# A change to a kernel

A Trainium2 kernel in raw Bass. Each change is traced through the code before it is run; then its result is given, and at the end why.

## The inputs

From the reference program:

~~~python
D_MODEL = 1024
BATCH = 1
SEQ = 2048
DEPTH = 2
CONV_WIDTH = 512
CONV_K = 3
POOL_WINDOWS = (2, 4, 8, 16)
POOL_WIDTH = 512
POOL_GROUP = POOL_WIDTH // len(POOL_WINDOWS)
EVEN_SIZES = (CONV_WIDTH, CONV_WIDTH, CONV_WIDTH, CONV_WIDTH, POOL_WIDTH, POOL_WIDTH)
EVEN_IN = sum(EVEN_SIZES)
EVEN_OUT = CONV_WIDTH + POOL_WIDTH
ATT_HEADS = 8
ATT_KV_HEADS = 2
ATT_HEAD_DIM = 64
ATT_WIDTH = ATT_HEADS * ATT_HEAD_DIM
ATT_KV_WIDTH = ATT_KV_HEADS * ATT_HEAD_DIM
WINDOW = 128
BLOCK = 128
MLSTM_HEADS = 4
MLSTM_QK_DIM = 64
MLSTM_V_DIM = 128
MLSTM_QK_WIDTH = MLSTM_HEADS * MLSTM_QK_DIM
MLSTM_WIDTH = MLSTM_HEADS * MLSTM_V_DIM
CHUNK = 64
ODD_SIZES = (ATT_WIDTH, ATT_KV_WIDTH, ATT_KV_WIDTH, ATT_WIDTH,
             MLSTM_QK_WIDTH, MLSTM_QK_WIDTH, MLSTM_WIDTH, MLSTM_HEADS, MLSTM_HEADS,
             MLSTM_WIDTH, MLSTM_WIDTH)
ODD_IN = sum(ODD_SIZES)
ODD_OUT = ATT_WIDTH + MLSTM_WIDTH
N_EVEN = (DEPTH + 1) // 2
N_ODD = DEPTH // 2
RMS_EPS = 1e-6
def setup_inputs(seed: int = 0) -> dict:
    key = jax.random.key(seed)
    ks = jax.random.split(key, 16)
    nrm = jax.random.normal
    D = D_MODEL
    return {
        "x": nrm(ks[0], (BATCH, SEQ, D), jnp.float32),
        "even_norm": 1.0 + 0.02 * nrm(ks[1], (N_EVEN, D), jnp.float32),
        "even_w_in": nrm(ks[2], (N_EVEN, D, EVEN_IN), jnp.float32) * D ** -0.5,
        "even_conv_w": nrm(ks[3], (N_EVEN, CONV_K, CONV_WIDTH), jnp.float32) * CONV_K ** -0.5,
        "even_pool_w": nrm(ks[4], (N_EVEN, len(POOL_WINDOWS), POOL_GROUP, POOL_GROUP), jnp.float32) * POOL_GROUP ** -0.5,
        "even_pool_scale": 1.0 + 0.02 * nrm(ks[5], (N_EVEN, POOL_WIDTH), jnp.float32),
        "even_w_out": nrm(ks[6], (N_EVEN, EVEN_OUT, D), jnp.float32) * EVEN_OUT ** -0.5,
        "odd_norm": 1.0 + 0.02 * nrm(ks[7], (N_ODD, D), jnp.float32),
        "odd_w_in": nrm(ks[8], (N_ODD, D, ODD_IN), jnp.float32) * D ** -0.5,
        "odd_i_bias": 0.1 * nrm(ks[9], (N_ODD, MLSTM_HEADS), jnp.float32),
        "odd_f_bias": 3.0 + 0.1 * nrm(ks[10], (N_ODD, MLSTM_HEADS), jnp.float32),
        "odd_sinks": 0.1 * nrm(ks[11], (N_ODD, ATT_HEADS), jnp.float32),
        "odd_w_out": nrm(ks[12], (N_ODD, ODD_OUT, D), jnp.float32) * ODD_OUT ** -0.5,
        "final_norm": 1.0 + 0.02 * nrm(ks[13], (D,), jnp.float32),
    }
def setup_inputs(seed=0):
    import zlib
    import numpy as np
    out = dict(_drawn_inputs(seed))
    spreads = {}
    factors = {'even_pool_scale': 3.672, 'odd_i_bias': 4.489, 'odd_sinks': 53.5, 'final_norm': 7.532}
    for name, (base, spread) in spreads.items():
        noise = np.random.default_rng([zlib.crc32(name.encode()), seed]).standard_normal(out[name].shape)
        drawn = base * np.exp(spread * noise) if base else spread * noise
        out[name] = __import__('jax').numpy.asarray(drawn.astype(out[name].dtype))
    for name, factor in factors.items():
        out[name] = (out[name] * factor).astype(out[name].dtype)
    return out
~~~

## The kernel

This version passes the check below. Parts that the changes do not touch are left out, as marked.

~~~python
from contextlib import ExitStack
import concourse.bass as bass
from concourse import mybir
F32 = mybir.dt.float32
F32R = mybir.dt.float32r
ALU = mybir.AluOpType
ACT = mybir.ActivationFunctionType
AX = mybir.AxisListType
P = 128
D = 1024
S = 2048
TB = 512
# ... lines 13 to 33 left out
SLOTS0, SLOTS = 4, 6
OOUT_ORDER = (2, 3, 0, 1)
PIECES = 2 * TT
WARM = 24
POOL_SETUP = 51
CONSTS = 7
IDENT_STEPS = 2
VEC_SETUP = 6 + HEADS
DVE_STEPS0, DVE_STEPS = 155, 167
T1, T3, T2, T4 = range(4)
PRODUCTS = P1, P2, P5, P6, P3, P4, P7 = range(7)
SUM1, SUM2, SUM4, SUM3 = range(4)
SUM_TILE = {SUM2: 0, SUM4: 1, SUM1: 2, SUM3: 3}
SUM_PLACE = {SUM3: 0, SUM4: 1, SUM1: 2, SUM2: 3}
ODD_BANK = (2, 0, 2, 0)
def trunk(nc, x, even_norm, even_w_in, even_conv_w, even_pool_w, even_pool_scale, even_w_out,
          odd_norm, odd_w_in, odd_i_bias, odd_f_bias, odd_sinks, odd_w_out, final_norm, out):
    ew, ow = even_w_in[0], odd_w_in[0]
    ewo, owo = even_w_out[0], odd_w_out[0]
    split_dram = nc.dram_tensor("split_weights", [HALVES, P, 2 * HALF], F32, kind="Internal").ap()
    combined_dram = nc.dram_tensor("combined_weights", [4, 4, P, 2 * HALF], F32, kind="Internal").ap()
    rows_dram = nc.dram_tensor("gate_rows", [MH, 2, TB], F32, kind="Internal").ap()
    def chan_unit(w, col):
        return [[(w[HALF * h:HALF * h + HALF, col:col + P].rearrange("(k p) c -> p k c", p=P), slice(0, P), 0, P)]
                for h in range(2)]
    def head_pair_unit(w, col, j):
        return [[(w[HALF * h:HALF * h + HALF, c:c + 64].rearrange("(k p) c -> p k c", p=P), slice(0, P), 64 * g, 64)
                 for g, c in enumerate((col + 64 * j, col + 256 + 64 * j))] for h in range(2)]
    def row_unit(w, row, col):
        return [[(w[row + P * h:row + P * h + P, col:col + HALF], slice(0, P), None, None)] for h in range(2)]
    def head_pair_rows(w, j, col):
        return [[(w[256 * g + 64 * i:256 * g + 64 * i + 64, col:col + HALF], slice(64 * g, 64 * g + 64), None, None)
                 for g in range(KVH)] for i in (j, j + 1)]
    units = []
    for c in range(4):
        units += [chan_unit(ew, o + P * c) for o in (E_CG, E_XA, E_BG, E_GA)]
    for g in range(GROUPS):
        units += [chan_unit(ew, o + P * g) for o in (E_U, E_GB)]
    units += [row_unit(ewo, 256 * kp, 512 * n) for n in range(2) for kp in range(4)]
    units += [row_unit(ow, 256 * kp, O_DV) for kp in range(4)]
    units += [chan_unit(ow, O_DK + P * i) for i in range(2)]
    units += [chan_unit(ow, O_DQ + P * i) for i in range(2)]
    units += [chan_unit(ow, O_CK), chan_unit(ow, O_CV)]
    units += [head_pair_unit(ow, O_CQ, j) for j in range(4)]
    for j in range(4):
        units += [chan_unit(ow, O_DO + P * j), chan_unit(ow, O_GD + P * j)]
    units += [head_pair_unit(ow, O_GC, j) for j in range(4)]
    units += [head_pair_rows(owo, 2 * kp, 512 * n) if kp < 2 else row_unit(owo, 256 * kp, 512 * n)
              for n in range(2) for kp in OOUT_ORDER]
    halves = [half for unit in units for half in unit]
    assert len(halves) == HALVES and HALVES % SLOTS0 == 0 and HALVES1 % SLOTS == 0
    out_half = lambda n, k: split_dram[2 * U_EOUT + 8 * n + k]
    product_weights = {P1: lambda k: out_half(0, k), P2: lambda k: out_half(0, 4 + k), P3: lambda k: out_half(1, 4 + k),
                       P4: lambda k: combined_dram[T4, k], P5: lambda k: combined_dram[T1, k],
                       P6: lambda k: combined_dram[T2, k], P7: lambda k: combined_dram[T3, k]}
    later = [split_dram[i] for i in range(2 * U_EOUT)]
    later += [product_weights[p](k) for p in PRODUCTS for k in range(4)]
    later += [split_dram[i] for i in range(2 * U_DV, HALVES)]
    assert len(later) == HALVES1
    staged_upto = [16 * sum(len(halves[j]) for j in range(i % STAGES, i + 1, STAGES)) for i in range(HALVES)]
    ctx = ExitStack()
    with ctx:
        def sb(name, shape, dt=F32):
            return ctx.enter_context(nc.sbuf_tensor(name, shape, dt))
        def sem(name):
            return ctx.enter_context(nc.semaphore(name))
        slots = [sb(f"slot{i}", [P, 2 * HALF], F32R) for i in range(SLOTS)]
        stages = sb("stages", [P, STAGES, HALF])
        stage = [stages[:, i, :] for i in range(STAGES)]
        w_hi = [t[:, 0:HALF] for t in slots]
        w_lo = [t[:, HALF:2 * HALF] for t in slots]
        h_hi = sb("h_hi", [P, KT, TB], F32R)
        h_lo = sb("h_lo", [P, KT, TB], F32R)
        y_hi = sb("y_hi", [P, KT, TB], F32R)
        y_lo = sb("y_lo", [P, KT, TB], F32R)
        xin = sb("xin", [P, TT, D])
        mixed = xin[:, :, :].rearrange("p t d -> p (t d)").rearrange("p (k t) -> p k t", k=KT)
        gate_rows = mixed[0:MH, 0:4, :]
        res = sb("res", [P, TT, D])
        gain = sb("gain", [P, D])
# ... lines 114 to 119 stand in the diff
        combined = [keys[:, :, :, :].rearrange("p a g w -> p (a g w)")[:, 2 * HALF * i:2 * HALF * (i + 1)]
                    for i in range(2)]
        k_hh = [keys[:, 0, g, :] for g in range(KVH)]
        k_ll = [keys[:, 1, g, :] for g in range(KVH)]
        q_mem = proj[:, 0:2 * TB].rearrange("p (j t) -> p j t", j=2)
        k_mem = proj[:, 2 * TB:4 * TB].rearrange("p (j t) -> p j t", j=2)
        v_mem = proj[:, 4 * TB:].rearrange("p (c h e) -> p c h e", c=TT, h=MH)
        PW = TB + 16
        distance, window = proj[:, 0:2 * P], proj[:, 2 * P:4 * P]
        temps = [[t[:, PW * i:PW * (i + 1)] for t in (work, proj)] for i in range(5)]
        conv_u, (conv_y, conv_c, conv_t, conv_g) = temps[0], [[t[:, 0:TB] for t in two] for two in temps[1:]]
        pool_u, pool_t, pool_g, pool_s, pool_d = temps
        pool_diff = [(pool_s, pool_d)[(g + 1) % 2][g % 2] for g in range(GROUPS)]
        xs = [work[:, D * i:D * i + D] for i in range(2)]
        scores = work[:, 0:4 * TB].rearrange("p (i k) -> p i k", i=8)
        p_hi, p_lo = y_hi[:, 6:8, :], y_lo[:, 6:8, :]
        low_rows = [work[0:HD, 4 * TB + TB * i:5 * TB + TB * i] for i in range(2)]
        row_bc = [work[:, 768 * i:768 * i + 512].rearrange("p (h t) -> p h t", h=MH) for i in range(2)]
        inter_bc = [work[:, 768 * i + 512:768 * i + 768].rearrange("p (h t) -> p h t", h=2) for i in range(2)]
        decay_w = work[:, 1536:2048].rearrange("p (h t) -> p h t", h=MH)
        k_wr = work[:, 2048:2304].rearrange("p (h t) -> p h t", h=MH)
        mem_tok = [work[:, 2304 + 512 * i:2816 + 512 * i].rearrange("p (h e) -> p h e", h=MH) for i in range(2)]
        q_plain = sb("q_plain", [P, MH, P])
        q_inter = sb("q_inter", [P, MH, P])
        k_hist = sb("k_hist", [P, P])
        v_att = sb("v_att", [P, TT + 1, KVH, 2 * HD], F32R)
        state = sb("state", [P, 2, ME + 1])
        bias = sb("bias", [P, HEADS, 2 * P])
        causal = sb("causal", [P, P])
        ident = sb("ident", [P, P])
        ones = sb("ones", [P, TT, MH, 1])
        conv_hist = sb("conv_hist", [P, 4, 2])
        pool_hist = sb("pool_hist", [P, GROUPS, 16])
        pool_w = sb("pool_w", [P, GROUPS, P])
        conv_w = sb("conv_w", [P, 3, 4])
        pool_sc = sb("pool_sc", [P, GROUPS])
        corr = sb("corr", [P, GROUPS, 16])
        first = sb("first", [P, 1])
        neg_sink = sb("neg_sink", [P, HEADS])
        wg_raw = sb("wg_raw", [P, KT, 2 * MH])
        wg = sb("wg", [P, KT, P], F32R)
        gate_bias = sb("gate_bias", [32 + MH, 1])
        ib, fb = gate_bias[0:MH, :], gate_bias[32:32 + MH, :]
        chunk_mask = sb("chunk_mask", [MH, TB])
        gate_sum = work[0:32 + MH, 2304:2816]
        row_u = work[0:MH, 3328:3840]
        row_t = mixed[0:MH, 4, :]
        row_c = mixed[0:MH, 5, :]
        row_m = mixed[0:MH, 6, :]
        m_prev = sb("m_prev", [MH, TT])
        carry_m = sb("carry_m", [MH, 1])
        carry_b = sb("carry_b", [MH, 1])
        cols = sb("cols", [P, 2, 3 * MH])
        den = sb("den", [P, 2, MH])
        sums = sb("sums", [P, 3, TT, 2])
        rs = sb("rs", [P, TT, 3])
        inv_sum = sb("inv_sum", [P, 4, 4])
        sm = sb("sm", [P, 2, 20])
        junk = sb("junk", [P, HALF])
        power = sb("power", [P, 1])
        eps = sb("eps", [P, 1])
        cv_chan = junk[:, :]
        gate_tanh = [proj[:, i * TB:(i + 1) * TB] for i in range(2)]
        gate_a, gate_b = proj[:, 2 * TB:3 * TB], proj[:, 3 * TB:4 * TB]
        att_gate = proj[:, 4 * TB:8 * TB].rearrange("p (j t) -> p j t", j=4)
        bank = [ctx.enter_context(nc.psum_tensor(f"bank{i}", [P, 512], F32)) for i in range(2)]
        pair_a = ctx.enter_context(nc.psum_tensor("pair_a", [P, 2, 512], F32))
        pair_b = ctx.enter_context(nc.psum_tensor("pair_b", [P, 2, 512], F32))
        pair_c = ctx.enter_context(nc.psum_tensor("pair_c", [P, 2, 512], F32))
        banks = [bank[0][:, :], bank[1][:, :], pair_a[:, 0, :], pair_a[:, 1, :],
                 pair_b[:, 0, :], pair_b[:, 1, :], pair_c[:, 0, :], pair_c[:, 1, :]]
        s_staged = [sem(f"staged{i}") for i in range(STAGES)]
        s_split = sem("split")
        s_half = sem("half_unit_done")
        s_saved = [sem(f"split_saved{i}") for i in range(SLOTS0)]
        s_slot = [sem(f"slot_loaded{i}") for i in range(SLOTS)]
        s_raw = [sem(f"raw_weights{i}") for i in range(4)]
        s_combined = sem("weights_combined")
        s_comb_hi = sem("combined_hi")
        s_comb_split = sem("combined_split")
# ... lines 200 to 204 left out
        s_part = sem("partial_residual")
        s_first_product = sem("first_product_copied")
# ... lines 207 to 297 left out
        def wait_product(eng, b, p):
            eng.wait_ge(s_half, b * HALVES1 - EXTRA + 2 * U_EOUT + 4 * (p + 1))
# ... lines 300 to 478 left out
        def _(pe):
# ... lines 480 to 501 left out
            def body(b, opening, closing):
# ... lines 503 to 510 left out
                def chan_half(u, h, dst, part):
                    sl = at(u, h) % ring
                    for kk in range(4):
                        k, c = 4 * h + kk, slice(kk * P, (kk + 1) * P)
                        last = mm3(dst[:, part], w_hi[sl][:, c], w_lo[sl][:, c],
                                   h_hi[:, k, part], h_lo[:, k, part], k == 0, k == KT - 1)
# ... lines 517 to 545 left out
                if opening:
                    for part, tiles in ((slice(0, 2 * P), 2), (slice(2 * P, TB), 4)):
                        pe.wait_ge(s_hlo, 2 * tiles)
                        for j in range(2):
                            if tiles == 2 and j == 1:
                                transposes(3, 3, 4)
                            for h in range(2):
                                slot(2 * (U_CONV + j) + h)
                                last = chan_half(U_CONV + j, h, banks[j], part)
# ... lines 555 to 638 left out
                def seven_products():
                    pe.wait_ge(s_pool_gate, b * 4 + 3)
                    for k in range(4):
                        product_of_y(P1, 0, 0, 0, k)
# ... lines 643 to 661 left out
                    pe.wait_ge(s_part, (b - 1) * 10 + 6)
                    for t2 in range(2):
# ... lines 664 to 669 left out
                        if t2 == 0:
                            last.then_inc(s_seven, 1)
                            pe.wait_ge(s_part, (b - 1) * 10 + 10)
# ... lines 673 to 792 left out
                def att_c(p):
# ... lines 794 to 802 left out
                    for kb in range(2):
                        for part in (p_hi, p_lo):
                            last = t.matmul(banks[2 + p % 2], v_att[:, sbk + kb, g, :], part[:, kb, :],
                                            start=kb == 0 and part is p_hi, stop=kb == 1 and part is p_lo)
# ... lines 807 to 846 left out
                            pe.wait_ge(s_hlo, 2 * (b * 8 + 2 * TT + tt - 2) + 2)
                        transposes(b * 8 + 2 * TT + tt, tt)
            body(0, True, False)
            for b in range(1, NB - 1):
                body(b, False, False)
            body(NB - 1, False, True)
        @block.scalar
        def _(act):
            a = nc.scalar
            def load_gain(scaled, vector):
                if scaled is not None:
                    act.wait_ge(s_xs, scaled)
                act.dma_start(gain[:, :], vector.partition_broadcast(P)).then_inc(s_gain, 16)
            load_gain(None, even_norm[0])
            consts = (
                    (pool_w[:, :, :], even_pool_w[0].rearrange("g c d -> c g d")),
                    (conv_w[:, :, :], even_conv_w[0].rearrange("k (c p) -> p k c", p=P)),
                    (pool_sc[:, :], even_pool_scale[0].rearrange("(g p) -> p g", p=P)),
                    (neg_sink[:, :], odd_sinks[0].partition_broadcast(P)),
                    (wg_raw[:, :, :], ow[:, O_DI:O_DI + 2 * MH].rearrange("(k p) c -> p k c", p=P)),
                    (ib, odd_i_bias[0].rearrange("(h o) -> h o", o=1)),
                    (fb, odd_f_bias[0].rearrange("(h o) -> h o", o=1)))
            out_rows = out[0]
            for tt in range(TT):
                act.sem_inc(s_store[tt], 1)
            def square(number, ph, src, tt, hf):
                if number is not None:
                    act.wait_ge(s_sq, number)
                a.activation(junk[:, :], src[:, tt, hf * HALF:(hf + 1) * HALF], ACT.Square,
                             scale=float(D) ** -0.5, accum_out=sums[:, ph, tt, hf:hf + 1]).then_inc(s_sq, 1)
            def evacuate(count, tt, base=0, first_bank=None):
                bk = base + 2 * (tt % 2) if first_bank is None else first_bank
                for hb in range(2):
                    act.wait_ge(s_xt, 2 * count + hb + 1)
                    a.activation(h_hi[:, 4 * hb:4 * hb + 4, tt * P:(tt + 1) * P],
                                 banks[bk + hb].rearrange("p (k t) -> p k t", k=4),
                                 ACT.Copy).then_inc(s_hhi, 1)
            for tt in range(TT):
                act.wait_ge(s_x[tt], 16)
                for hf in range(2):
                    square(2 * tt + hf if tt + hf else None, 0, xin, tt, hf)
                if tt >= 2:
                    evacuate(tt - 2, tt - 2, 4)
            evacuate(TT - 2, TT - 2, 4)
            evacuate(TT - 1, TT - 1, 4)
            load_gain(TT, odd_norm[0])
            for dst, src in consts:
                act.dma_start(dst, src, allow_slow_non_contiguous=True).then_inc(s_const, 16)
            act.wait_ge(s_pool, POOL_SETUP)
            def body(b, closing):
                sq = b * 24 + 8
                for c in range(4):
                    wait_unit(act, b, U_CONV + 4 * c)
                    if c >= 2:
                        act.wait_ge(s_ye, b * 8 + c - 1)
                    a.activation(conv_c[c % 2], banks[4 * (c % 2)], ACT.Copy).then_inc(s_conv_c, 1)
                    wait_unit(act, b, U_CONV + 4 * c + 3)
                    a.activation(conv_t[c % 2], banks[4 * (c % 2) + 3], ACT.Tanh, scale=0.5).then_inc(s_conv_t, 1)
                for g in range(GROUPS):
                    wait_unit(act, b, U_POOL + 2 * g)
                    act.wait_ge(s_ye, b * 8 + 3 + g)
                    a.activation(pool_u[g % 2][:, 16:PW], banks[2 * (g % 2)], ACT.Copy).then_inc(s_pool_u, 1)
                    wait_unit(act, b, U_POOL + 2 * g + 1)
                    a.activation(pool_t[g % 2][:, 0:TB], banks[2 * (g % 2) + 1], ACT.Tanh,
                                 scale=0.5).then_inc(s_pool_t, 1)
                if opening_block(b):
                    for tt in range(TT):
                        act.wait_ge(s_res, b * 8 + tt + 1)
                        square(sq + tt, 1, res, tt, 0)
                    for tt in range(TT):
                        act.wait_ge(s_res, b * 8 + 4 + tt + 1)
                        square(sq + 4 + tt, 1, res, tt, 1)
                        if tt == 1:
                            evacuate(b * 8 + TT, 0)
                    for tt in range(1, TT):
                        evacuate(b * 8 + TT + tt, tt)
                else:
                    for i in (SUM1, SUM2, SUM4, SUM3):
                        act.wait_ge(s_sums, b * 4 - 4 + 4)
                        place, cols4 = SUM_PLACE[i], slice(SUM_TILE[i] * P, (SUM_TILE[i] + 1) * P)
# ... lines 927 to 932 stand in the diff
                    def odd_evacuate(tt):
                        evacuate(b * 8 + TT + tt, tt, first_bank=ODD_BANK[tt])
                    for i, (tt, hf) in enumerate(((0, 0), (1, 0), (0, 1), (1, 1))):
                        odd_square(i, tt, hf)
                    odd_evacuate(0)
                    odd_evacuate(1)
                    for i, (tt, hf) in enumerate(((2, 0), (2, 1), (3, 0), (3, 1))):
                        odd_square(4 + i, tt, hf)
                    odd_evacuate(2)
                    odd_evacuate(3)
                load_gain(b * 8 + 2 * TT, final_norm if closing else even_norm[0])
                a.activation(v_mem[:, :, :, ME:ME + 1], ones[:, :, :, :], ACT.Copy).then_inc(s_v_ones, 1)
                for tt in range(TT):
                    wait_tile(act, b, VALUES, tt)
                    a.activation(v_mem[:, tt, :, 0:ME], banks[4 + tt].rearrange("p (h e) -> p h e", h=MH),
                                 ACT.Copy).then_inc(s_v_mem, 1)
                act.wait_ge(s_const, 16 * CONSTS)
                act.wait_ge(s_gmm, b + 1)
                a.activation(gate_sum, banks[2][64:96 + MH, :], ACT.Copy).then_inc(s_gate_low, 1)
                act.wait_ge(s_gate_sum, b + 1)
                a.activation(row_t[:, :], gate_sum[32:32 + MH, :], ACT.Abs, bias=fb).then_inc(s_row_abs, 1)
                act.wait_ge(s_row_abs, b + 1)
                a.activation(row_t[:, :], row_t[:, :], ACT.Exp, scale=-1.0).then_inc(s_row_exp, 1)
                act.wait_ge(s_row_exp, b + 1)
                a.activation(row_t[:, :], row_t[:, :], ACT.Ln, bias=1.0).then_inc(s_row_ln, 1)
                for i in range(2):
                    wait_unit(act, b, U_DK + i)
                    a.activation(k_mem[:, i, :], banks[i], ACT.Copy).then_inc(s_k_mem, 1)
                def key_hi(src, ks):
                    for g in range(KVH):
                        for half in range(2):
                            last = a.activation(k_hh[g][64 * half:64 * half + 64, ks],
                                                src[64 * g:64 * g + 64], ACT.Copy)
                    return last
                key_hi(k_hist, slice(0, P)).then_inc(s_kh_hi, 1)
                a.activation(v_att[:, 0, :, :], v_att[:, TT, :, :].bitcast(F32), ACT.Copy).then_inc(s_hist, 1)
                act.wait_ge(s_rows_end, b + 1)
                a.activation(gate_rows[:, 0:3, :], gate_rows[:, 0:3, :], ACT.Exp).then_inc(s_rows_exp, 1)
                act.wait_ge(s_rows_exp, b + 1)
                act.dma_start(rows_dram[:, 0, :], gate_rows[:, 0, :]).then_inc(s_rowst, 16)
                act.dma_start(rows_dram[:, 1, :], gate_rows[:, 3, :]).then_inc(s_rowst, 16)
                def broadcast(c):
                    if c >= 2:
                        act.wait_ge(s_mem_state, b * 4 + c - 1)
                    r = rows_dram[:, :, c * P:(c + 1) * P]
                    act.dma_start(row_bc[c % 2], r[:, 1, :].partition_broadcast(P)).then_inc(s_bc[c % 2], 16)
                    for g in range(2):
                        act.dma_start(inter_bc[c % 2][64 * g:64 * g + 64],
                                      r[g:MH:2, 0, :].partition_broadcast(64)).then_inc(s_bc[c % 2], 16)
                def memory_query(i):
                    wait_unit(act, b, U_DQ + i)
                    a.activation(q_mem[:, i, :], banks[i], ACT.Copy, scale=QSCALE).then_inc(s_q_mem, 1)
                memory_query(0)
                act.wait_ge(s_rowst, b * 32 + 32)
                broadcast(0)
                memory_query(1)
                def mem_q(c):
                    if c:
                        act.wait_ge(s_ma, b * 4 + c)
                    else:
                        act.wait_ge(s_q_mem, b * 2 + 2)
                    for g in range(2):
                        last = a.activation(q_plain[64 * g:64 * g + 64, g:MH:2, :],
                                            q_mem[64 * g:64 * g + 64, :, c * P:(c + 1) * P], ACT.Copy)
                    last.then_inc(s_q_plain, 1)
                mem_q(0)
                broadcast(1)
                def mem_exp(c):
                    act.wait_ge(s_mem_masked, b * 4 + c + 1)
                    if c:
                        act.wait_ge(s_mb, b * 4 + c)
                    for h in range(MH):
                        last = a.activation(decay_w[:, h, :], row_bc[c % 2][:, h, :], ACT.Exp,
                                            bias=cols[:, c % 2, h:h + 1])
                    last.then_inc(s_mem_exp, 1)
                    if c < TT - 1:
                        mem_q(c + 1)
                def mem_out(c):
                    act.wait_ge(s_mtr, b * 4 + c + 1)
                    a.activation(mixed[:, 4:8, c * P:(c + 1) * P], banks[2].rearrange("p (h t) -> p h t", h=MH),
                                 ACT.Copy).then_inc(s_mem_out, 1)
                def att_query(j):
                    wait_unit(act, b, U_CQ + j)
                    for g in range(KVH):
                        r = slice(64 * g, 64 * g + 64)
                        last = a.activation(q_att[g][r, j, :], banks[j % 2][r], ACT.Copy, scale=QSCALE)
# ... lines 1019 to 1022 left out
                a.activation(k_hist[:, :], banks[0][:, TB - P:TB], ACT.Copy).then_inc(s_k_hi, 1)
                mem_exp(0)
                wait_unit(act, b, U_CV)
                a.activation(cv_chan[:, :], banks[1], ACT.Copy).then_inc(s_cv_chan, 1)
# ... lines 1027 to 1031 left out
                a.activation(v_att[:, 1:TT + 1, :, 0:HD], banks[2].rearrange("p (t g d) -> p t g d", t=TT, g=KVH),
                             ACT.Copy).then_inc(s_v_att, 1)
# ... lines 1034 to 1049 left out
                for s in range(12):
                    if s == 1:
                        mem_out(3)
                    if 3 <= s < PIECES + 3:
# ... lines 1054 to 1057 left out
                        a.activation(low_rows[p % 2], banks[2 + p % 2][HD:P], ACT.Copy).then_inc(s_att_low, 1)
                    if 2 <= s < PIECES + 2:
                        act.wait_ge(s_ab, b * 8 + s - 1)
                        for kb in range(2):
                            a.activation(p_hi[:, kb, :], pair_c[:, kb, :], ACT.Copy).then_inc(s_p_hi, 1)
                    if s < PIECES:
                        att_exp(s)
                        act.wait_ge(s_att_sum, b * 8 + s + 1)
                        for j in range(4):
                            sc = scores[:, 4 * (s % 2) + j, :]
                            last = a.activation(sc, sc, ACT.Copy, scale=inv_sum[:, s % 4, j:j + 1])
# ... lines 1069 to 1073 left out
                for j in range(4):
                    act.wait_ge(s_att_y, b * 4 + j + 1)
                    a.activation(y_hi[:, j, :], att_gate[:, j, :], ACT.Copy).then_inc(s_att_yhi, 1)
# ... lines 1077 to 1107 left out
        def _(dve):
# ... lines 1109 to 1146 left out
            def body(b, closing):
# ... lines 1148 to 1174 left out
                    link(v.tensor_scalar(y, u[:, 0:TB], conv_w[:, 0, c:c + 1], None, ALU.mult))
                    for k in (1, 2):
                        link(v.scalar_tensor_tensor(y, u[:, k:k + TB], conv_w[:, k, c:c + 1], y, ALU.mult, ALU.add))
                    wait_unit(dve, b, U_CONV + 4 * c + 2)
                    step(v.tensor_tensor(y, y, banks[bk + 2], ALU.mult))
                    dve.wait_ge(s_conv_t, b * 4 + c + 1)
                    link(v.scalar_tensor_tensor(conv_g[q], conv_t[q], 1.0, banks[bk + 3], ALU.add, ALU.mult))
                    link(v.scalar_tensor_tensor(y, y, 0.5, conv_g[q], ALU.mult, ALU.mult))
                    split_y(c, y if opening_block(b) else y[:, 0:2 * P], s_ye)
                def pool_pre(g):
                    q, w = g % 2, 2 << g
                    u, bufs = pool_u[q], (pool_s[q], pool_d[q])
                    step(v.tensor_copy(u[:, 0:16], pool_hist[:, g, :]))
                    dve.wait_ge(s_pool_u, b * 4 + g + 1)
                    sync()
                    step(v.tensor_copy(pool_hist[:, g, :], u[:, TB:TB + 16]))
                    src, off = u, 1
                    for level in range(g + 1):
                        dst = bufs[level % 2]
                        lo = 2 * off - 1
                        link(v.tensor_tensor(dst[:, lo:PW], src[:, lo:PW], src[:, lo - off:PW - off], ALU.add))
                        src, off = dst, 2 * off
                    link(v.tensor_tensor(src[:, 16:32], src[:, 16:32], corr[:, g, :], ALU.mult))
                    v.scalar_tensor_tensor(pool_diff[g][:, 16:PW], src[:, 16:PW], 1.0 / w, u[:, 16:PW],
                                           ALU.mult, ALU.subtract).then_inc(s_pool_diff, 1)
                    dve.wait_ge(s_pool_t, b * 4 + g + 1)
                    v.scalar_tensor_tensor(pool_g[q][:, 0:TB], pool_t[q][:, 0:TB], 1.0, banks[2 * q + 1],
                                           ALU.add, ALU.mult).then_inc(s_pool_gate, 1)
                def pool_end(g):
                    q = g % 2
                    dve.wait_ge(s_pm, b * 4 + g + 1)
                    dve.wait_ge(s_pool_gate, b * 4 + g + 1)
                    y = pool_t[q][:, 0:TB]
                    link(v.scalar_tensor_tensor(y, banks[4 + g], pool_sc[:, g:g + 1], pool_g[q][:, 0:TB],
                                                ALU.mult, ALU.mult))
                    if not opening_block(b):
                        early, late = y[:, 0:2 * P], y[:, 2 * P:TB]
                        a11, a21, sum1, sum2 = [sums4[:, g, i, :] for i in range(4)]
                        link(v.tensor_tensor(sum1, a21, late, ALU.add))
                        link(v.tensor_tensor(sum2, sum1, a11, ALU.subtract))
                        link(v.tensor_tensor(a11, a11, a21, ALU.subtract))
                        v.tensor_tensor(a21, early, sum2, ALU.subtract).then_inc(s_sums, 1)
                    split_y(4 + g, y, s_ye)
                pool_pre(0)
                for g in range(1, GROUPS):
                    pool_pre(g)
                    pool_end(g - 1)
                pool_end(GROUPS - 1)
                def residual0(n, tt):
                    wait_tile(dve, b, OUT0 + n, tt)
                    if n == 0:
                        dve.wait_ge(s_store[tt], b * 16 + 1)
                    c = slice(n * 512, n * 512 + 512)
                    v.tensor_tensor(res[:, tt, c], banks[4 * n + tt], xin[:, tt, c], ALU.add).then_inc(s_res, 1)
                tile1 = b * 8 + TT
                def odd_scale(tt):
                    dve.wait_ge(s_root, b * 12 + TT + tt + 1)
                    scale(tile1 + tt, 1, res, tt)
                if opening_block(b):
                    for tt in range(TT):
                        residual0(0, tt)
                    residual0(1, 0)
                    dve.wait_ge(s_gain, b * 48 + 32)
                    odd_scale(0)
                    residual0(1, 1)
                    residual0(1, 2)
                    odd_scale(1)
                    split_h(tile1, 0)
                    residual0(1, 3)
                    odd_scale(2)
                    split_h(tile1 + 1, 1)
                    odd_scale(3)
                    split_h(tile1 + 2, 2)
                    split_h(tile1 + 3, 3)
                else:
                    def sum_lo(i):
                        place, cols4 = SUM_PLACE[i], slice(SUM_TILE[i] * P, (SUM_TILE[i] + 1) * P)
                        dve.wait_ge(s_sum_hi, b * 4 - 4 + i + 1)
                        v.tensor_tensor(h_lo[:, :, cols4].rearrange("p (k t) c -> p k t c", k=4),
                                        sums4[:, :, place, :].rearrange("p k (t c) -> p k t c", t=2),
# ... lines 1255 to 1261 stand in the diff
                    def whole(tt, n, term, parts):
                        dve.wait_ge(s_part, part(parts))
                        c = slice(n * 512, n * 512 + 512)
                        v.tensor_tensor(res[:, tt, c], xin[:, tt, c], term, ALU.add).then_inc(s_res, 1)
                    def last_tile(t2):
                        v.tensor_tensor(total[t2], total[t2], banks[6 + t2], ALU.add).then_inc(s_twelve, 1)
                        dve.wait_ge(s_twelve, b * 4 - 4 + 2 + t2 + 1)
                        whole(2 + t2, 0, total[t2], 9 + t2)
                        whole(2 + t2, 1, total[t2], 5 + t2)
# ... lines 1271 to 1282 stand in the diff
                        whole(tt, 0, banks[4 + tt], tt + 1)
                    wait_product(dve, b, P5)
                    for tt in range(TT):
# ... lines 1286 to 1294 stand in the diff
                        dve.wait_ge(s_part, part(3 + tt))
                        partial(tt, 1, total[tt])
                    wait_product(dve, b, P3)
                    for tt in range(2):
                        whole(tt, 1, banks[4 + tt], 7 + tt)
                    dve.wait_ge(s_gain, b * 48 + 32)
                    odd_scale(0)
                    odd_scale(1)
                    wait_product(dve, b, P4)
                    for tt in (2, 3):
                        partial(tt, 0, banks[tt - 2])
                    odd_split(0)
                    dve.wait_ge(s_seven, b)
                    last_tile(0)
                    odd_split(1)
                    wait_product(dve, b, P7)
                    last_tile(1)
                    odd_scale(2)
                    odd_scale(3)
                    odd_split(2)
                    odd_split(3)
                dve.wait_ge(s_gate_low, b + 1)
                v.tensor_tensor(gate_sum, banks[2][0:32 + MH, :], gate_sum, ALU.add).then_inc(s_gate_sum, 1)
                dve.wait_ge(s_gate_sum, b + 1)
                step(v.tensor_scalar(row_u[:, :], gate_sum[0:MH, :], ib, None, ALU.add))
                dve.wait_ge(s_row_abs, b + 1)
                step(v.tensor_scalar(row_m[:, :], gate_sum[32:32 + MH, :], fb, 0.0, ALU.add, ALU.min))
                dve.wait_ge(s_row_ln, b + 1)
                sync()
                link(v.tensor_tensor(row_m[:, :], row_m[:, :], row_t[:, :], ALU.subtract))
                step(v.tensor_tensor_scan(row_c[:, :], chunk_mask[:, :], row_m[:, :], 0.0, ALU.mult, ALU.add))
                link(v.memset(row_t[:, :], 0.0))
                step(v.tensor_tensor(row_u[:, :], row_u[:, :], row_c[:, :], ALU.subtract))
                step(v.tensor_copy(row_t[:, 0:1], carry_b[:, :]))
                step(v.tensor_tensor(m_prev[:, 0:1], carry_m[:, :], carry_b[:, :], ALU.add))
                link(v.tensor_copy(row_t[:, P:TB:P], row_c[:, P - 1:TB - 1:P]))
                link(v.tensor_tensor_scan(row_m[:, :], row_t[:, :], row_u[:, :], carry_m[:, :], ALU.add, ALU.max))
                step(v.tensor_tensor(m_prev[:, 1:TT], row_m[:, P - 1:TB - 1:P], row_c[:, P - 1:TB - 1:P], ALU.add))
                step(v.tensor_copy(carry_m[:, :], row_m[:, TB - 1:TB]))
                step(v.tensor_copy(carry_b[:, :], row_c[:, TB - 1:TB]))
                step(v.tensor_scalar(gate_rows[:, 3, :], row_m[:, :], -1.0, None, ALU.mult))
                link(v.scalar_tensor_tensor(gate_rows[:, 1, :], row_c[:, :], -1.0, row_m[:, :],
                                            ALU.mult, ALU.subtract))
                by_chunk = lambda r: r.rearrange("h (c t) -> h c t", c=TT)
                v.tensor_tensor(by_chunk(gate_rows[:, 2, :]), by_chunk(row_u[:, :]),
                                row_m[:, P - 1:TB:P].unsqueeze(2).broadcast_to([MH, TT, P]), ALU.subtract)
                v.tensor_tensor(by_chunk(gate_rows[:, 0, :]), by_chunk(gate_rows[:, 3, :]),
                                m_prev[:, :].unsqueeze(2).broadcast_to([MH, TT, P]), ALU.add).then_inc(s_rows_end, 1)
                def mem_pre(c):
                    q, a = c % 2, slice(c * P, (c + 1) * P)
                    dve.wait_ge(s_bc[q], b * 96 + 48 * (c // 2) + 48)
                    step(v.tensor_tensor(row_bc[q], row_bc[q], causal[:, :].unsqueeze(1).broadcast_to([P, MH, P]), ALU.add))
                    dve.wait_ge(s_ma, b * 4 + c + 1)
                    v.tensor_copy(cols[:, q, :], banks[5][:, 256:268]).then_inc(s_mem_masked, 1)
                    if c:
                        dve.wait_ge(s_mb, b * 4 + c)
                    for g in range(2):
                        r = slice(64 * g, 64 * g + 64)
                        step(v.tensor_tensor(q_inter[r, g:MH:2, :], q_mem[r, :, a], inter_bc[q][r], ALU.mult))
                    dve.wait_ge(s_mem_masked, b * 4 + c + 1)
                    step(v.tensor_tensor(k_wr, banks[5][:, 0:256].rearrange("p (h d) -> p h d", h=MH),
                                         cols[:, q, MH:2 * MH].unsqueeze(2).broadcast_to([P, MH, MD]), ALU.mult))
                    dve.wait_ge(s_mem_exp, b * 4 + c + 1)
                    v.tensor_tensor(decay_w, banks[4].rearrange("p (h t) -> p h t", h=MH), decay_w,
                                    ALU.mult).then_inc(s_mem_scored, 1)
                def mem_post(c):
                    q = c % 2
                    dve.wait_ge(s_mb, b * 4 + c + 1)
                    step(v.tensor_copy(den[:, 0, :].rearrange("p (b i) -> p b i", b=2), pair_c[:, :, ME:2 * ME + 2:ME + 1]))
                    for i in range(2):
                        last = v.scalar_tensor_tensor(state[:, i, :], state[:, i, :], inter_bc[q][:, i, P - 1:P],
                                                      banks[3][:, 129 * i:129 * i + 129], ALU.mult, ALU.add)
                    last.then_inc(s_mem_state, 1)
                    sync()
                    link(v.scalar_tensor_tensor(den[:, 1, :], den[:, 0, :], -1.0, den[:, 0, :], ALU.mult, ALU.max))
                    link(v.tensor_tensor(den[:, 1, :], den[:, 1, :], cols[:, q, 2 * MH:3 * MH], ALU.max))
                    link(v.reciprocal(den[:, 1, :], den[:, 1, :]))
                    if c >= 2:
                        dve.wait_ge(s_mtr, b * 4 + c - 1)
                    for i in range(2):
# ... lines 1375 to 1531 left out
~~~

## The check

Each version is built for the chip and then run in the instruction-level simulator with its race detector on. The run must end, and the outputs must be finite and agree with the reference within bounds. A version can fail by a data race, a semaphore race, a deadlock, NaN or inf, wrong values, a read of memory that it has not written, or a refusal by the build. The simulator fills memory that was never written with NaN and refuses most reads of bytes that still belong to an earlier tile. The race detector takes semaphore waits and drains, with what follows from them, as order. Queue order serves between TensorE's matmuls and transposes, except in the row-tile case below; on another engine it does not order a compute instruction's write after an earlier compute instruction's read, whatever the distance. It also counts as data races, when nothing orders them, two engines on one PSUM bank and 32-partition quadrant, reads included; two matmuls from different row tiles of one tiling mode into one bank and quadrant; and two Pool instructions in which different Q7 cores both read or both write the same 16 partitions, the cores being counted from each operand's start partition. A wait on an engine's compute instruction covers its earlier compute instructions. Most reads of SBUF or PSUM bytes last written under another tensor's name are refused, padding included.

## Change 1, to the kernel above

~~~diff
--- before.py
+++ after.py
@@ -114,6 +114,7 @@
         proj = sb("proj", [P, 8 * TB + MH * TT])
         work = sb("work", [P, 8 * TB])
         sums4 = res[:, :, :].rearrange("p k (s t) -> p k s t", s=4)
+        total = [work[:, 2048 + 512 * i:2560 + 512 * i] for i in range(2)]
         q_att = [y_hi, y_lo]
         KW = P + TB
         keys = sb("keys", [P, 2, KVH, KW], F32R)
@@ -927,6 +928,9 @@
                         a.activation(h_hi[:, :, cols4].rearrange("p (k t) c -> p k t c", k=4),
                                      sums4[:, :, place, :].rearrange("p k (t c) -> p k t c", t=2),
                                      ACT.Copy).then_inc(s_sum_hi, 1)
+                    wait_product(act, b, P1)
+                    for tt in range(2):
+                        a.activation(total[tt], banks[tt], ACT.Copy).then_inc(s_first_product, 1)
                     def odd_square(i, tt, hf):
                         act.wait_ge(s_res, b * 8 + i + 1)
                         square(sq + i, 1, res, tt, hf)
@@ -1255,7 +1259,6 @@
                                         h_hi[:, :, cols4].bitcast(F32).rearrange("p (k t) c -> p k t c", k=4),
                                         ALU.subtract).then_inc(s_sum_lo, 1)
                     part = lambda n: b * 10 - 10 + n
-                    total = [work[:, 2048 + 512 * i:2560 + 512 * i] for i in range(2)]
                     def partial(tt, n, term):
                         c = slice(n * 512, n * 512 + 512)
                         v.tensor_tensor(xin[:, tt, c], xin[:, tt, c], term, ALU.add).then_inc(s_part, 1)
@@ -1271,12 +1274,12 @@
                     def odd_split(tt):
                         split_h(tile1 + tt, tt, first_bank=ODD_BANK[tt])
                     sum_lo(SUM1)
-                    wait_product(dve, b, P1)
-                    for tt in range(2):
-                        partial(tt, 0, banks[tt])
                     sum_lo(SUM2)
                     sum_lo(SUM4)
                     sum_lo(SUM3)
+                    for tt in range(2):
+                        dve.wait_ge(s_first_product, b * 2 - 2 + tt + 1)
+                        partial(tt, 0, total[tt])
                     wait_product(dve, b, P2)
                     dve.wait_ge(s_sum_lo, b * 4)
                     for tt in range(2):
@@ -1286,9 +1289,7 @@
                         partial(tt, 1, banks[6 + tt % 2])
                     wait_product(dve, b, P6)
                     for tt in range(2):
-                        v.tensor_copy(total[tt], banks[tt]).then_inc(s_first_product, 1)
-                    for tt in range(2):
-                        dve.wait_ge(s_first_product, b * 2 - 2 + tt + 1)
+                        dve.wait_ge(s_part, part(tt + 1))
                         v.tensor_tensor(total[tt], total[tt], banks[2 + tt], ALU.add).then_inc(s_twelve, 1)
                     for tt in range(2):
                         dve.wait_ge(s_twelve, b * 4 - 4 + tt + 1)
~~~

### Trace

1. Hunks in order.
   - Hunk 1: `total` (work columns 2048:2560 and 2560:3072) is defined beside `sums4`.
   - Hunk 2: ScalarE, after its four sum copies, waits for P1, copies banks 0 and 1 to `total`, and increments `s_first_product`.
   - Hunk 3: the VectorE-local definition of `total` goes.
   - Hunk 4: VectorE's P1 wait goes; its two P1 partials move behind all four `sum_lo` calls, wait on `s_first_product` and read `total`.
   - Hunk 5: VectorE's copy of banks 0/1 after P6 goes; the add of banks 2/3 waits on `s_part` instead.

2. Names and legality. `work` is allocated on the line before `sums4`, so `total` can be formed there and both engine bodies can see it. The copy is fp32, 512 columns, PSUM to SBUF on ScalarE; the Trainium skill gives that engine PSUM reads and fp32 internal arithmetic, so the value survives. No allocation grows.

3. Are columns 2048:3072 free when ScalarE writes? With PW=528, `temps[3][0]` is 1584:2112 and `temps[4][0]` is 2112:2640. `pool_diff[2]` is `pool_d[0]`, so TensorE's pool product for group 2 reads bytes under both `total` tiles. P1 waits for `s_pool_gate, b * 4 + 3`, which alone would not prove the pool products finished. However, the new copies follow `act.wait_ge(s_sums, b * 4 - 4 + 4)`. For b=1 this needs four increments, the fourth made in `pool_end(3)` after `dve.wait_ge(s_pm, b * 4 + g + 1)`, that is s_pm >= 8. All pool products and all VectorE work on pool_s/pool_d precede it. That wait closes the reuse.

4. Older tenants: `low_rows[0]` and `low_rows[1]` are rows 0:64 of exactly these two ranges, and `mem_tok` and `gate_sum` overlap too. Their VectorE readers belong to the previous block and precede the current `s_sums` increments in VectorE's stream. TensorE readers, if any, precede P1, whose completion ScalarE awaits. `xs` ends at column 2048. The later `gate_sum` write waits for `s_gmm, b + 1`; the gate products need the whole of h, including `split_h` of tile 3, after the last read of `total`.

5. Counts of `s_first_product`: two per non-opening block. Block 1 waits for 1 and 2, block 2 for 3 and 4, block 3 for 5 and 6, matching `b * 2 - 2 + tt + 1`. ScalarE is now the only printed producer and copies tt=0 before tt=1.

6. Does the added P1 wait make a cycle? ScalarE emits all four `s_sum_hi` before it, so the four `sum_lo` calls can run. P1 was issued on TensorE after the third pool gate and uses y chunks 0 to 3, already split by the conv part. TensorE's printed waits for s_part 6 and 10 lie after P1. VectorE reaches its partials, waits for ScalarE, then P2. Nothing upstream waits on the moved partials.

7. Banks 0/1: P2 goes to 4/5, P5 to 6/7, P6 to 2/3, P3 to 4/5; P4 is the next tenant of 0/1. Its guard is in omitted lines. It formerly had to protect VectorE's late copy of those banks, after P6 and after s_part 6. Whether that guard is `s_first_product`, `s_twelve`, or an s_part value beyond 6, each now implies both ScalarE copies: `s_twelve` and those partials follow VectorE's waits on `s_first_product`. VectorE no longer reads P1 from these banks, so no two readers meet there either.

8. Accumulator hazards. The first partials read `total`, then P6's add overwrites it. For b=1 the s_part increments are: P1 partials 1, 2; P5 partials 3 to 6; P6 partials 7, 8; P4 partials 9, 10. `dve.wait_ge(s_part, part(tt + 1))` waits for 1 and 2, ordering write after read. The ScalarE write precedes through `s_first_product`. The following partial waits on `s_twelve`; `last_tile` comes after `whole(tt, 1, ..., 7 + tt)`, so its overwrite also follows the reads.

9. Do the later steps keep their values? `whole(tt, 0, banks[4 + tt], tt + 1)` still waits for s_part 1 and 2. It overwrites `sums4` through res, but s_sum_lo b*4 is awaited first, and every `sum_lo` waited on ScalarE's reads. `total` remains P1 plus P6 plus P7, and xin gets P1 exactly once per tile 0/1.

10. Weighing: no fault found. The riskiest access is ScalarE's early write over `pool_diff[2]`, closed by the s_sums wait and the s_pm wait behind it. The remaining uncertainty is TensorE's unprinted guard for P4. The forecast is a pass.

Verdict before the run: it passes the check (chance of passing: 88 in 100).

### Result

The version passed the check. It also gave the right result on a Trainium2 chip.

## Why change 1 passed

A near version failed with a data race:

~~~text
PsumBankConflict: PSUM bank conflict (core 0): DVE READ(bank0) and the earlier Activation READ(bank0) both use PSUM bank 0, partitions 0-31, and nothing orders them: the earlier instruction is Activation instruction #301 and engine DVE is only synchronized with Activation instructions through #297.
Prior Instruction I-12221 : ACT Activation wait:S[half_unit_done]>=R[Activation_tmp_12218] out=[dt.float32@work_set+2048:[[4096, 128], [1, 512]]] in=[dt.float32@bank0_set:[[512, 128], [1, 512]], 0, 1, 0] func=ActivationFunctionType.Copy  update:S[first_product_copied]++1
[cut]
~~~

From that version to this one:

~~~diff
--- before.py
+++ after.py
@@ -1275,10 +1275,10 @@
                         split_h(tile1 + tt, tt, first_bank=ODD_BANK[tt])
                     sum_lo(SUM1)
-                    wait_product(dve, b, P1)
-                    for tt in range(2):
-                        partial(tt, 0, banks[tt])
                     sum_lo(SUM2)
                     sum_lo(SUM4)
                     sum_lo(SUM3)
+                    for tt in range(2):
+                        dve.wait_ge(s_first_product, b * 2 - 2 + tt + 1)
+                        partial(tt, 0, total[tt])
                     wait_product(dve, b, P2)
                     dve.wait_ge(s_sum_lo, b * 4)
@@ -1290,5 +1290,5 @@
                     wait_product(dve, b, P6)
                     for tt in range(2):
-                        dve.wait_ge(s_first_product, b * 2 - 2 + tt + 1)
+                        dve.wait_ge(s_part, part(tt + 1))
                         v.tensor_tensor(total[tt], total[tt], banks[2 + tt], ALU.add).then_inc(s_twelve, 1)
                     for tt in range(2):
~~~

The place most easily broken is PSUM banks 0 and 1. ScalarE now drains P1 with `a.activation(total[tt], banks[tt], ACT.Copy)`, and VectorE also needs P1 for its partial sums. VectorE stays off those banks because it waits on `s_first_product` and then runs `partial(tt, 0, total[tt])`, reading SBUF.

The near version shows what this prevents. There VectorE kept `wait_product(dve, b, P1)` and `partial(tt, 0, banks[tt])`. Both engines were then released by the same TensorE product, with nothing between them. The message names Activation #301, the Copy from bank0 into work_set+2048, which is the new `total[0]` copy. VectorE was synchronized only through #297. The VectorE instruction is not identified, but it is likely the first P1 partial.

The deciding rule comes from the message and the task's check: two engines on one bank and quadrant conflict when nothing orders them, reads included. The Trainium skill's PSUM page agrees: ScalarE-read against VectorE-read raised the collision error in its measurements, and colliding reads mostly return wrong data. So the near version would endanger a chip run too, though no chip run of it is shown.

The early write into `work` is kept right by the wait for four `s_sums` increments. The fourth follows `dve.wait_ge(s_pm, b * 4 + g + 1)`, so the pool products that read `pool_d[0]` have finished.

The trace in hindsight. Step 7 decided it: VectorE "no longer reads P1 from these banks", exactly the pair the near version's message concerns. Step 3 soundly closed the other risk, the reuse of `work`.

Step 9 is false in "xin gets P1 exactly once per tile 0/1". P1 enters columns 0:512 through `partial(tt, 0, total[tt])`, and columns 512:1024 inside P1 plus P6 through `partial(tt, 1, total[tt])`, so twice per tile.

Step 7's guard before P4 lies in left-out lines. Step 4 likewise leaned on unprinted readers of `low_rows` and `mem_tok` and on the unprinted gate products. The pass settles these doubts for the race detector only; the right result on the chip adds no proof of ordering.

To carry over. When a PSUM evacuation moves to another engine, check that the old engine's remaining reads of that bank go to the SBUF copy behind the copy's semaphore, or are themselves ordered against the copy, since two engines that only read one bank and quadrant still conflict when nothing orders them.
